# A change to a kernel

A Trainium2 kernel in raw Bass. Each change is traced through the code before it is run; then its result is given, and at the end why.

## The inputs

From the reference program:

~~~python
D_MODEL = 1024
BATCH = 1
SEQ = 1024
DEPTH = 1
DEC_BATCH = 8
DEC_SEQ = 1
PAST_LEN = 8192
PAGE_SIZE = 128
E_CONV = D_MODEL
E_POOL = D_MODEL
CONV_WIDTH = 31
CONV_BUF = CONV_WIDTH - 1
POOL_WINDOWS = (2, 4, 8, 16)
N_POOL_GROUPS = len(POOL_WINDOWS)
POOL_GROUP = E_POOL // N_POOL_GROUPS
POOL_BUF = max(POOL_WINDOWS) - 1
N_BRANCH = 2
D_IN = 3 * E_CONV + 2 * E_POOL + N_BRANCH * D_MODEL
RMS_EPS = 1e-6
LN_EPS = 1e-5
kernel_name = "conv_pool_gated_hybrid_step"
_drawn_inputs = setup_inputs
def setup_inputs(seed: int = 0) -> dict:
    key = jax.random.key(seed)
    ks = jax.random.split(key, 24)
    f32 = jnp.float32
    nrm = lambda k, s, sc: jax.random.normal(k, s, f32) * sc
    return {
        "x_prompt": nrm(ks[0], (BATCH, SEQ, D_MODEL), 1.0),
        "x_sample": nrm(ks[1], (DEC_BATCH, DEC_SEQ, D_MODEL), 1.0),
        "state_conv": nrm(ks[2], (DEPTH, DEC_BATCH, CONV_BUF, E_CONV), 1.0),
        "state_pool": nrm(ks[3], (DEPTH, DEC_BATCH, POOL_BUF, E_POOL), 1.0),
        "c_prompt": nrm(ks[4], (BATCH, D_MODEL), 1.0),
        "c_sample": nrm(ks[5], (DEC_BATCH, D_MODEL), 1.0),
        "w_ada": nrm(ks[6], (DEPTH, D_MODEL, 3 * D_MODEL), 0.5 * D_MODEL ** -0.5),
        "b_ada": nrm(ks[7], (DEPTH, 3 * D_MODEL), 0.01),
        "g_norm": 1.0 + nrm(ks[8], (DEPTH, D_MODEL), 0.02),
        "w_in": nrm(ks[9], (DEPTH, D_MODEL, D_IN), D_MODEL ** -0.5),
        "w_dw": nrm(ks[10], (DEPTH, CONV_WIDTH, E_CONV), CONV_WIDTH ** -0.5),
        "b_dw": nrm(ks[11], (DEPTH, E_CONV), 0.01),
        "ln_g": 1.0 + nrm(ks[12], (DEPTH, E_CONV), 0.02),
        "ln_b": nrm(ks[13], (DEPTH, E_CONV), 0.01),
        "w_a_out": nrm(ks[14], (DEPTH, E_CONV, D_MODEL), E_CONV ** -0.5),
        "w_grp": nrm(ks[15], (DEPTH, N_POOL_GROUPS, POOL_GROUP, POOL_GROUP), POOL_GROUP ** -0.5),
        "pool_scale": 1.0 + nrm(ks[16], (DEPTH, E_POOL), 0.1),
        "w_b_out": nrm(ks[17], (DEPTH, E_POOL, D_MODEL), E_POOL ** -0.5),
        "w_out": nrm(ks[18], (DEPTH, D_MODEL, D_MODEL), D_MODEL ** -0.5),
        "g_final": 1.0 + nrm(ks[19], (D_MODEL,), 0.02),
    }
def setup_inputs(seed=0):
    import zlib
    import numpy as np
    out = dict(_drawn_inputs(seed))
    spreads = {}
    factors = {'b_ada': 4.135,
     'g_norm': 2.839,
     'b_dw': 8.0,
     'ln_g': 8.0,
     'ln_b': 8.0,
     'pool_scale': 5.896,
     'g_final': 2.836}
    for name, (base, spread) in spreads.items():
        noise = np.random.default_rng([zlib.crc32(name.encode()), seed]).standard_normal(out[name].shape)
        drawn = base * np.exp(spread * noise) if base else spread * noise
        out[name] = __import__('jax').numpy.asarray(drawn.astype(out[name].dtype))
    for name, factor in factors.items():
        out[name] = (out[name] * factor).astype(out[name].dtype)
    return out
~~~

## The kernel

This version passes the check below. Parts that the changes do not touch are left out, as marked.

~~~python
from contextlib import ExitStack
import concourse.bass as bass
from concourse import mybir
F32 = mybir.dt.float32
F32R = mybir.dt.float32r
ACT = mybir.ActivationFunctionType
ALU = mybir.AluOpType
AX_X = mybir.AxisListType.X
P = 128
D = 1024
SEQ = 1024
NSAMP = 8
TOK = SEQ + NSAMP
CHUNKS = 3
CW = TOK // CHUNKS
KT = D // P
# ... lines 17 to 19 left out
POOL_MAX = 16
POOL_BUF = POOL_MAX - 1
DOUBLINGS = 4
NMOD = 1 + NSAMP
ADA_CHUNK = 512
ADA_BLOCKS = ADA_CHUNK // P
QUAD = 32
QUADS = P // QUAD
QCOLS = TOK // QUADS
TOKBS = 4
TOKB = CW // TOKBS
RMS_EPS = 1e-6
LN_EPS = 1e-5
HALF = TOK // 2
HALVES = (slice(0, HALF), slice(HALF, TOK))
QW = HALF // 2
KH = KT // 2
FORM_COLS = KH * P
RAW_SLOTS = 5
# ... lines 39 to 45 stand in the diff
    ("pool_in", 1), ("pool_z", 1), ("merge_b", 0), ("merge_a", 1), ("conv_z", 1), ("glu_gate", 2),
    ("glu_value", 2), ("pool_in", 2), ("pool_z", 2), ("merge_b", 1), ("conv_z", 2), ("merge_a", 2),
# ... lines 48 to 51 left out
N = len(PAIR_ORDER)
PAIR_OF = {pair: n for n, pair in enumerate(PAIR_ORDER)}
MIX_IN = {3: (0, 0), 4: (0, 1), 9: (1, 0), 10: (1, 1), 16: (2, 0), 17: (2, 1), 23: (3, 0), 24: (3, 1)}
# ... lines 55 to 62 stand in the diff
OUT_AT = {item: i for i, item in enumerate(OUT_ITEMS)}
FIRST_STRASSEN = JOB_OUT + 2
# ... lines 65 to 67 left out
def item_table():
    items = [(form, 0) for form in ("P1", "P5", "P6", "P2", "P7")]
    for n in range(1, N):
        if n in MIX_IN:
            items += [("P1", n), ("P3", n - 1), ("P4", n - 1), ("P6", n), ("MIX", n), ("P7", n), ("P2", n), ("P5", n)]
        else:
            items += [("P1", n), ("P3", n - 1), ("P6", n), ("P4", n - 1), ("P7", n), ("P5", n), ("P2", n)]
    return items + [("P4", N - 1), ("P3", N - 1)]
# ... lines 76 to 83 stand in the diff
T_OF = {"P6": 0, "P7": 1, "P5": 2, "P4": 3}
def act_output_table():
    done = {}
    for q, (form, n) in enumerate(ITEMS):
# ... lines 88 to 124 left out
    form, n = ITEMS[slot - 1]
# ... lines 126 to 128 left out
    if form in ("P5", "P3"):
# ... lines 130 to 195 left out
LAST_ORDER = [0, 2, 1]
B_HI = [0, 1, 2, 3, 8, 9, 10, 11]
B_LO = [4, 5, 6, 7, 12, 13, 14, 15]
# ... lines 199 to 205 stand in the diff
    with ExitStack() as ctx:
        base = (nc.sbuf_base + 31) // 32 * 32
        def at(name, shape, dt, offset):
            return nc.alloc_sbuf_tensor_at(name, [P] + shape, dt, offset=offset)
        ROW = TOK * 4
        zone_h = base
        zone_g = zone_h + 2 * KT * ROW
        zone_b = zone_g + 2 * KT * ROW
        zone_rest = zone_b + KT * ROW + 448
        hr = at("hr", [2 * KT, TOK], F32R, zone_h)
        hf = at("hf", [2 * KT, TOK], F32, zone_h)
        gr = at("gr", [2 * KT, TOK], F32R, zone_g)
        gf = at("gf", [2 * KT, TOK], F32, zone_g)
        bf = at("bf", [KT, TOK], F32, zone_b)
        br = at("br", [KT, TOK], F32R, zone_b)
        tr = at("tr", [4, 2, KH, HALF], F32R, zone_g)
        tf = at("tf", [4, 2, KH, HALF], F32, zone_g)
# ... lines 223 to 239 left out
        raw5 = place("raw5", [RAW_SLOTS, FORM_COLS], F32)
        w_raw = at("w_raw", [2, KT * P], F32, zone_rest)
# ... lines 242 to 244 left out
        w_hi = at("w_hi", [2, KT * P], F32R, pool_at)
        w_lo = at("w_lo", [2, KT * P], F32R, pool_at + 2 * KT * P * 4)
# ... lines 247 to 250 left out
        pool_s1 = place("pool_s1", [POOL_MAX + SEQ], F32)
# ... lines 252 to 262 left out
        ada_b = place("ada_b", [6, ADA_BLOCKS], F32)
        c_act = place("c_act", [KT, QUAD], F32)
        pick = place("pick", [NMOD], F32)
        mod = place("mod", [6, ADA_BLOCKS, NMOD], F32)
        one = place("one", [1], F32)
        eps = place("eps", [3], F32)
        ones = one[:].broadcast_to([P, P])
# ... lines 270 to 280 stand in the diff
        x_rstd = stage_hi[:, 0, 0:QCOLS]
# ... lines 282 to 284 left out
        ps8 = ctx.enter_context(nc.psum_tensor("ps8", [P, 8, 512], F32))
        ps = ps8[:, 0:6, :].rearrange("p (s c) t -> p s c t", s=2)
        aux = ps8[:, 6:8, :]
        def ps_job(s):
            return ps[:, s % 2, :, 0:CW]
        def bank_a(n):
# ... lines 291 to 296 stand in the diff
            kind = PAIR_ORDER[n][0]
# ... lines 298 to 304 left out
        def out_t(form, part, full=False):
            j = T_OF[form]
# ... lines 307 to 320 stand in the diff
            if q >= LAST:
# ... lines 322 to 335 left out
        def cols(c):
            return slice(c * CW, (c + 1) * CW)
        def sem(name):
            return ctx.enter_context(nc.semaphore(name))
# ... lines 340 to 345 left out
        raw_full = [sem("raw_full0"), sem("raw_full1")]
        first_half_loaded = [sem("first_half_loaded0"), sem("first_half_loaded1")]
        raw_loaded = [sem(f"raw_loaded{i}") for i in range(RAW_SLOTS)]
# ... lines 349 to 351 left out
        sigb_loaded = [sem(f"sigb_loaded{i}") for i in range(4)]
# ... lines 353 to 359 stand in the diff
# ... lines 360 to 382 left out
        t_summed = sem("t_summed")
        t_hi_done = sem("t_hi_done")
        t_lo_done = sem("t_lo_done")
        gate_done = sem("gate_done")
        gate_rows_ready = sem("gate_rows_ready")
        gate_turned = sem("gate_turned")
        gate_ready = sem("gate_ready")
        w_hi_done = sem("w_hi_done")
        w_lo_done = sem("w_lo_done")
        pe_done = sem("pe_done")
        act_evac = sem("act_evac")
        sum_first = [sem(f"sum_first{i}") for i in range(6)]
        sum_copied = [sem("sum_copied0"), sem("sum_copied1")]
        sum_added = [sem("sum_added0"), sem("sum_added1")]
        item_hi = sem("item_hi")
        item_lo = sem("item_lo")
        item_done = sem("item_done")
        seeded = sem("seeded")
        u2_ready = sem("u2_ready")
        u3_ready = sem("u3_ready")
        c11_out = sem("c11_out")
        c12_out = sem("c12_out")
        c21_out = sem("c21_out")
        c22_out = sem("c22_out")
# ... lines 407 to 412 left out
        dve_evac = sem("dve_evac")
# ... lines 414 to 420 left out
        b_lo_done = sem("b_lo_done")
# ... lines 422 to 426 left out
        y_var_done = sem("y_var_done")
# ... lines 428 to 432 left out
        a_lo_done = sem("a_lo_done")
        m_full = sem("m_full")
        m_hi_done = sem("m_hi_done")
        m_lo_done = sem("m_lo_done")
# ... lines 437 to 449 left out
        def _(sp):
# ... lines 451 to 544 left out
            def load_main(s):
                if s < JOB_B + 4:
# ... lines 547 to 553 stand in the diff
            for k in range(2, 4):
                sp.wait_ge(stage_free[k], 16 * len(STORES))
            sp.dma_start(hf[:, KT:KT + 2, :], t["sig_b"][:, 0:2]).then_inc(sigb_loaded[0], 16)
# ... lines 557 to 572 left out
            sp.dma_start(hf[:, 0:KT, :], t["silu_z"]).then_inc(siluz_loaded, 16)
            for s in range(JOB_B + 6, JOB_A + 2):
# ... lines 575 to 591 stand in the diff
            def load_out_item(i):
# ... lines 593 to 599 left out
                if form == "P1":
                    source = t["w_main"][tile][:, lower]
                elif form == "P2":
                    source = t["w_main"][tile][:, upper]
                elif form == "P4":
                    source = t["w_main"][tile + 1][:, upper]
                else:
# ... lines 607 to 613 stand in the diff
            sp.wait_ge(x_new_ready, 1)
# ... lines 615 to 620 left out
            load_x(5)
# ... lines 622 to 633 stand in the diff
                sp.dma_start(t["y"][:, m0:m1, columns], hf[:, KT + m0:KT + m1, columns]).then_inc(out_stored, 16)
            sp.wait_ge(out_stored, 16 * len(OUT_PARTS))
# ... lines 636 to 642 stand in the diff
            return t["w_sums"][2 * c:2 * c + 2, n].rearrange("a p c -> p a c")
# ... lines 644 to 694 left out
        def _(pe):
# ... lines 696 to 801 left out
            def block_product(q, bank, x_hi, x_lo, n_k=KH, start=False):
                wh, wl = ring(q)
                for k in range(n_k):
                    w_cols = slice(k * P, (k + 1) * P)
                    for c in range(2):
                        t_cols = slice(c * QW, (c + 1) * QW)
                        nc.tensor.matmul(bank[:, c, :], wh[:, w_cols], x_hi[:, k, t_cols], start=start and k == 0, stop=False,
                                         skip_group_check=True)
                        nc.tensor.matmul(bank[:, c, :], wh[:, w_cols], x_lo[:, k, t_cols], start=False, stop=False,
                                         skip_group_check=True)
                    for c in range(2):
                        t_cols = slice(c * QW, (c + 1) * QW)
                        last = nc.tensor.matmul(bank[:, c, :], wl[:, w_cols], x_hi[:, k, t_cols], start=False, stop=(k == n_k - 1),
                                                skip_group_check=True)
                return last
# ... lines 817 to 862 left out
            def job(s_par, hi, lo, after_k=None, before_k=None):
                for k in range(KT):
                    if before_k:
                        before_k(k)
                    last = k_step(s_par, k, slice(k * P, (k + 1) * P), hi[k], lo[k], KT)
                    if after_k:
                        after_k(k)
                last.then_inc(pe_done, 1)
# ... lines 871 to 888 left out
            def job_pairs(first, count, hi, lo):
                for s in range(first, first + count):
                    pe.wait_ge(w_lo_done, lo_count(s))
                    pe.wait_ge(dve_evac, s - 1 - JOB_B)
                    job(s % 2, hi, lo)
# ... lines 894 to 920 left out
            def single(s, hi, lo, before_k=None):
                pe.wait_ge(w_lo_done, lo_count(s))
                pe.wait_ge(dve_evac, s - 1 - JOB_B)
                job(s % 2, hi, lo, before_k=before_k)
            def gate_chunk(n):
                pe.wait_ge(gate_loaded, 16 * (n + 1))
                for k in range(KT):
                    last = modulation_product(aux[:, n, :], k, gate_raw)
                last.then_inc(gate_done, 1)
            def gate_turn(n):
# ... lines 931 to 951 stand in the diff
                if form == "P1":
                    pe.wait_ge(dve_evac, FIRST_STRASSEN - 1 + (n - OUT_A) - JOB_B)
                    block_product(OUT_SPLIT + i, bank_a(n), gr[:, 0:KH, HALVES[0]], gr[:, KT:KT + KH, HALVES[0]], start=True).then_inc(item_done, 1)
# ... lines 955 to 1020 left out
        def _(act):
            def split_hi(slot, n, loaded):
                act.wait_ge(raw_full[slot], loaded)
                nc.scalar.activation(w_hi[:, slot, 0:n], w_raw[:, slot, 0:n], ACT.Copy).then_inc(w_hi_done, 1)
# ... lines 1025 to 1089 left out
            def item_split(q):
                n = item_columns(q)
                if q < 2:
                    act.wait_ge(pe_done, 3)
                elif q < 6:
# ... lines 1095 to 1106 stand in the diff
                act.wait_ge(pe_done, s + 1)
# ... lines 1108 to 1140 left out
            def b_split_hi(e):
                if e < 6:
                    act.wait_ge(b_loaded[e], 16)
                    nc.scalar.activation(gr[:, B_HI[e], :], gf[:, B_LO[e], :], ACT.Copy).then_inc(b_hi_done, 1)
# ... lines 1145 to 1150 stand in the diff
                act.wait_ge(item_done, slot)
# ... lines 1152 to 1187 left out
                if slot in POOL_HI_AT:
                    g, x = POOL_HI_AT[slot]
                    act.wait_ge(p_ready, 2 * g + x + 1)
# ... lines 1191 to 1201 stand in the diff
                    b_split_hi(1)
# ... lines 1203 to 1205 left out
            store_tile(N - 1, 0)
# ... lines 1207 to 1213 stand in the diff
            for c in range(CHUNKS):
                act.wait_ge(mean_done, c + 1)
                nc.scalar.activation(row_mean[:, cols(c)], aux[:, c % 2, 0:CW], ACT.Copy).then_inc(mean_ready, 1)
            for e in range(KT):
                if e == 5:
                    split_for(JOB_B + 1)
# ... lines 1220 to 1225 stand in the diff
            def silu_y(e):
# ... lines 1227 to 1232 left out
            for e in range(KT):
                act.wait_ge(a_full, e + 1)
                nc.scalar.activation(br[:, e, :], full_a, ACT.Copy).then_inc(a_hi_done, 1)
                if e in (1, 3, 5):
                    split_for(JOB_B + 4 + e // 2)
# ... lines 1238 to 1251 stand in the diff
                nc.scalar.activation(square, row, ACT.Square).then_inc(x_new_squared, 1)
                act.wait_ge(x_new_squared, n + 1)
                nc.scalar.activation(row, row, ACT.Copy, scale=vecs[:, G_FINAL, m:m + 1]).then_inc(x_new_scaled, 1)
            def tile_square(n, m):
                if n >= 2:
# ... lines 1257 to 1273 stand in the diff
            out_t_hi("P7", 2)
# ... lines 1275 to 1280 left out
            item_split(OUT_SPLIT + 3)
# ... lines 1282 to 1288 stand in the diff
                    nc.scalar.activation(halves(u2_out), bank_a(n), ACT.Copy).then_inc(u2_ready, 1)
# ... lines 1290 to 1321 left out
        def _(dve):
            v = nc.vector
            links = [0]
            def link(ins):
                links[0] += 1
                ins.then_inc(dve_chain, 1)
                dve.wait_ge(dve_chain, links[0])
# ... lines 1329 to 1331 left out
            def wide(ap, n):
                return ap.unsqueeze(2).broadcast_to([P, ap.shape[1], n])
# ... lines 1334 to 1416 left out
            def item_lo_part(q):
                n = item_columns(q)
                dve.wait_ge(item_hi, q + 1)
                hi, lo = ring(q)
                v.tensor_tensor(lo[:, 0:n], raw5[:, raw_slot(q), 0:n], hi[:, 0:n].bitcast(F32), ALU.subtract).then_inc(item_lo, 1)
# ... lines 1422 to 1518 left out
            def tap(g, x):
# ... lines 1520 to 1528 left out
                ins = v.scalar_tensor_tensor(out=y, in0=conv_u[:, x, k:k + SEQ], scalar=par_all[:, g, x, k:k + 1], in1=y,
# ... lines 1530 to 1577 left out
                b_split_lo(e)
# ... lines 1579 to 1585 stand in the diff
                dve.wait_ge(pe_done, s + 1)
                dve.wait_ge(sigb_loaded[m // 2], 16)
                row = hf[:, KT + m, :]
# ... lines 1589 to 1615 left out
            for e in range(KT):
# ... lines 1617 to 1622 left out
                link(v.tensor_tensor(hr[:, e, :], full_a, br[:, e, :].bitcast(F32), ALU.subtract))
# ... lines 1624 to 1645 stand in the diff
                    w = min(CW, SEQ - c * CW)
                    last = v.scalar_tensor_tensor(out=hf[:, KT + m, c * CW:c * CW + w], in0=ps[:, (JOB_OUT + m) % 2, c, 0:w],
                                                  scalar=gate[:, 0:1], in1=x_res(m)[:, c * CW:c * CW + w], op0=ALU.mult, op1=ALU.add)
                if c1 == CHUNKS:
                    xs = hf[:, KT + m, SEQ:TOK]
                    link(v.tensor_tensor(xs, ps[:, (JOB_OUT + m) % 2, CHUNKS - 1, CW - NSAMP:CW], gate[:, 1:NMOD], ALU.mult))
# ... lines 1652 to 1658 stand in the diff
                dve.wait_ge(xres_loaded[m], 16)
# ... lines 1660 to 1672 left out
            def out_result(i):
                form, n = OUT_ITEMS[i]
                m = OUT_TILE[n]
                landed = 16 * (m // 2 + 1)
# ... lines 1677 to 1683 stand in the diff
                                           in1=halves(x_res(m)[:, first]), op0=ALU.mult, op1=ALU.add).then_inc(c11_out, 1)
# ... lines 1685 to 1752 left out
            def last_sum(c, tiles):
                for j in tiles:
                    dve.wait_ge(x_new_squared, KT - 2 + 2 * c + j + 1)
                    columns = cols(LAST_ORDER[c])
                    ins = v.tensor_tensor(sq_sum[:, columns], sq_sum[:, columns], bf[:, KT - 1 - j, columns], ALU.add)
# ... lines 1758 to 1792 left out
def kernel(**inputs):
# ... lines 1794 to 1815 left out
    ada_b = b_ada[order].reshape(6, ADA_BLOCKS, P).transpose(2, 0, 1)
# ... lines 1817 to 1844 left out
    for k, shape in outs.items():
# ... lines 1846 to 1852 stand in the diff
        return x.transpose(2, 1, 0).reshape(x.shape[2], D)
# ... lines 1854 to 1859 left out
~~~

## The check

Each version is built for the chip and then run in the instruction-level simulator with its race detector on. The run must end, and the outputs must be finite and agree with the reference within bounds. A version can fail by a data race, a semaphore race, a deadlock, NaN or inf, wrong values, a read of memory that it has not written, or a refusal by the build. The simulator fills memory that was never written with NaN and refuses most reads of bytes that still belong to an earlier tile.

## Change 1, to the kernel above

~~~diff
--- before.py
+++ after.py
@@ -39,7 +39,9 @@
 FIRST_JOBS = [("glu_gate", 0), ("glu_gate", 1), ("glu_value", 0), ("glu_value", 1)]
 JOB_B = len(FIRST_JOBS)
 JOB_A = JOB_B + KT
-JOB_OUT = JOB_A + KT
+PLAIN_A = 3
+JOB_A_LAST = JOB_A + PLAIN_A
+JOB_OUT = JOB_A_LAST + 1
 JOBS = JOB_OUT + KT
 PAIR_ORDER = [
     ("pool_in", 0), ("pool_z", 0), ("merge_a", 0), ("conv_z", 0), ("glu_gate", 1), ("glu_value", 1),
@@ -55,8 +57,13 @@
 FIRST_PAIR_BLOCK = len(FIRST_JOBS)
 MAIN_B = FIRST_PAIR_BLOCK + 2 * N
 MIX_WIDTH = 2 * P
-SUM_CHUNKS = N // 2 + 1
-OUT_A, OUT_B = N, N + 1
+SUM_CHUNKS = N // 2 + 2
+A_A, A_B, OUT_A, OUT_B = range(N, N + 4)
+A_TILE = {A_A: PLAIN_A, A_B: PLAIN_A + 2}
+A_ITEMS = [("P1", A_A), ("P1", A_B), ("P6", A_A), ("P2", A_A), ("P7", A_A), ("P5", A_A), ("P6", A_B), ("P4", A_A), ("P3", A_A),
+           ("P2", A_B), ("P7", A_B), ("P5", A_B), ("P4", A_B), ("P3", A_B)]
+A_AT = {item: i for i, item in enumerate(A_ITEMS)}
+M_ORDER = [0, 1, 2, 4, 3, 6, 5, 7]
 OUT_TILE = {OUT_A: 2, OUT_B: 4}
 OUT_ITEMS = [("P1", OUT_A), ("P1", OUT_B), ("P6", OUT_A), ("P2", OUT_A), ("P7", OUT_A), ("P5", OUT_A), ("P4", OUT_A), ("P3", OUT_A),
              ("P6", OUT_B), ("P2", OUT_B), ("P7", OUT_B), ("P5", OUT_B), ("P4", OUT_B), ("P3", OUT_B)]
@@ -76,8 +83,9 @@
 ITEMS = item_table()
 LAST = len(ITEMS)
 AT = {item: q for q, item in enumerate(ITEMS)}
-OUT_LAST = LAST + len(OUT_ITEMS)
-OUT_SPLIT = LAST + 4
+A_SPLIT = LAST + 4
+OUT_SPLIT = A_SPLIT + len(A_ITEMS)
+A_LAST = LAST + len(A_ITEMS)
 OUT_T_LO = ["P6", "P7", "P5", "P4"]
 SUM_OF = {"P5": 0, "P6": 1, "P7": 2, "P3": 3}
 SUMS_ADDED = {"P5": 32, "P7": 32, "P6": 48, "P3": 64}
@@ -199,7 +207,13 @@
 N_PAR = CONV_W + 2
 N_POOLC = DOUBLINGS + 1 + 2 * POOL_MAX
 def lo_count(s):
-    return 2 + s + 1 if s < JOB_B else s + 1
+    if s < JOB_B:
+        return 2 + s + 1
+    return s + 1 if s < JOB_A_LAST else s + 2
+def main_tile(s):
+    if s < JOB_A_LAST:
+        return MAIN_B + s - JOB_B
+    return MAIN_B + 2 * KT - 1 if s == JOB_A_LAST else MAIN_B + 2 * KT + s - JOB_OUT
 def raw_count(s):
     return 16 * (s // 2 + 1) if s < JOB_B else 16 * (s // 2)
 def build(nc, t):
@@ -270,11 +284,13 @@
         minus_gate = place("minus_gate", [2, ADA_BLOCKS], F32)
         assert cursor[0] <= nc.sbuf_usable_end, (cursor[0], nc.sbuf_usable_end)
         ada_rows = at("ada_rows", [2, ADA_CHUNK], F32, zone_h + (2 * KT - 2) * ROW)
-        gate_raw = at("gate_raw", [KT, ADA_CHUNK], F32, zone_g + 4 * ROW)
+        gate_raw = at("gate_raw", [KT, ADA_CHUNK], F32, zone_g + 12 * ROW)
         gate_rows = at("gate_rows", [ADA_CHUNK], F32, ext_at)
         out_tr = [at("out_tr_h", [2, 2, KH, HALF], F32R, zone_h), at("out_tr_b", [2, 2, KH, HALF], F32R, zone_b)]
         out_tf = [at("out_tf_h", [2, 2, KH, HALF], F32, zone_h), at("out_tf_b", [2, 2, KH, HALF], F32, zone_b)]
         u2_out, u3_out = row_mean[:, 0:HALF], row_mean[:, HALF:TOK]
+        u2_a = {A_A: u2_out, A_B: pool_s1[:, 0:HALF]}
+        u3_a = {A_A: u3_out, A_B: pool_s1[:, HALF:TOK]}
         sq_tile = pool_s1[:, 0:TOK]
         stage = [stage_lo[:, 0, :], stage_lo[:, 1, :], stage_hi[:, 0, :], stage_hi[:, 1, :]]
         sq_sum = stage_hi[:, 0, :]
@@ -291,6 +307,8 @@
             return ps8[:, n % 2 * 2:n % 2 * 2 + 2, 0:QW]
         bank_b = ps8[:, 4:6, 0:QW]
         bank_c = ps8[:, 6:8, 0:QW]
+        bank_a_of = {A_A: ps8[:, 4:6, 0:QW], A_B: ps8[:, 2:4, 0:QW]}
+        bank_b_of_a = ps8[:, 0:2, 0:QW]
         def halves(ap):
             return ap.rearrange("p (c t) -> p c t", c=2)
         def row_of(n, x):
@@ -307,14 +325,16 @@
             return (out_tf if full else out_tr)[j // 2][:, j % 2, part]
         def x_res(m):
             return stage_lo[:, m % 2, :] if m < KT - 2 else hf[:, m - (KT - 2), :]
+        def sig_a_row(m):
+            return stage[m % 4]
         def raw_slot(q):
-            return (q - OUT_SPLIT) % 4 if q >= OUT_SPLIT else q % RAW_SLOTS
+            if q >= OUT_SPLIT:
+                return (q - OUT_SPLIT) % 4
+            return (q - A_SPLIT + 2) % 4 if q >= A_SPLIT else q % RAW_SLOTS
         def raw_landed(q):
-            if q < OUT_SPLIT:
-                return 16 * (q // RAW_SLOTS + 1)
-            return 16 * (len(range(raw_slot(q), OUT_SPLIT, RAW_SLOTS)) + (q - OUT_SPLIT) // 4 + 1)
+            return 16 * sum(raw_slot(p) == raw_slot(q) for p in range(q + 1))
         def ring(q):
-            if q >= OUT_SPLIT:
+            if q >= A_SPLIT:
                 s, half = raw_slot(q) // 2, raw_slot(q) % 2
                 cols_ = slice(half * FORM_COLS, (half + 1) * FORM_COLS)
                 return w_hi[:, s, cols_], w_lo[:, s, cols_]
@@ -353,7 +373,7 @@
         y_loaded = [sem(f"y_loaded{i}") for i in range(4)]
         siluz_loaded = sem("siluz_loaded")
         eye_loaded = sem("eye_loaded")
-        siga_loaded = [sem("siga_loaded0"), sem("siga_loaded1")]
+        siga_loaded = [sem(f"siga_loaded{i}") for i in range(4)]
         xres_loaded = [sem("xres_loaded0"), sem("xres_loaded1")]
         xlast_loaded = [sem("xlast_loaded0"), sem("xlast_loaded1")]
         stage_free = [sem(f"stage_free{i}") for i in range(4)]
@@ -547,7 +567,7 @@
                     sp.wait_ge(item_lo, LAST + 4)
                 else:
                     sp.wait_ge(w_lo_done, lo_count(s - 2))
-                sp.dma_start(w_raw[:, s % 2, :], t["w_main"][MAIN_B + s - JOB_B]).then_inc(raw_full[s % 2], 16)
+                sp.dma_start(w_raw[:, s % 2, :], t["w_main"][main_tile(s)]).then_inc(raw_full[s % 2], 16)
             sp.wait_ge(item_done, LAST)
             load_main(JOB_B + 2)
             load_main(JOB_B + 3)
@@ -575,17 +595,58 @@
                 load_main(s)
             sp.wait_ge(p_ready, 2 * PAIRS)
             sp.dma_start(eye_end[:], t["eye"]).then_inc(eye_loaded, 16)
+            def load_sig_a(m):
+                sp.dma_start(sig_a_row(m), t["sig_a"][:, m]).then_inc(siga_loaded[m % 4], 16)
+            def load_a_item(i):
+                form, n = A_ITEMS[i]
+                if i < 4:
+                    sp.wait_ge(w_lo_done, lo_count(JOB_A + 1 + i // 2))
+                else:
+                    sp.wait_ge(item_lo, A_SPLIT + i - 3)
+                tile = MAIN_B + KT + A_TILE[n]
+                q = A_SPLIT + i
+                if form == "P1":
+                    source = t["w_main"][tile][:, lower]
+                elif form == "P2":
+                    source = t["w_main"][tile][:, upper]
+                elif form == "P4":
+                    source = t["w_main"][tile + 1][:, upper]
+                else:
+                    sp.wait_ge(sum_added[n // 2 % 2], 64 * (n // 4) + SUMS_ADDED[form])
+                    source = t["w_sums"][n, SUM_OF[form]]
+                sp.dma_start(raw5[:, raw_slot(q), :], source).then_inc(raw_loaded[raw_slot(q)], 16)
+            sp.wait_ge(b_lo_done, KT)
+            load_sig_a(0)
+            load_sig_a(1)
             sp.wait_ge(pe_done, JOB_A)
-            sp.dma_start(gf[:, KT:KT + 2, :], t["sig_a"][:, 0:2]).then_inc(siga_loaded[0], 16)
             sp.dma_start(gate_raw[:], t["w_ada"][4]).then_inc(gate_loaded, 16)
             load_main(JOB_A + 2)
-            sp.dma_start(gf[:, KT + 2:2 * KT, :], t["sig_a"][:, 2:KT]).then_inc(siga_loaded[1], 16)
-            load_main(JOB_A + 3)
-            load_main(JOB_A + 4)
+            sp.wait_ge(y_var_done, CHUNKS)
+            load_sig_a(2)
+            sp.wait_ge(a_lo_done, KT)
+            load_sig_a(3)
+            load_a_item(0)
+            load_a_item(1)
             sp.wait_ge(gate_done, 1)
             sp.dma_start(gate_raw[:], t["w_ada"][5]).then_inc(gate_loaded, 16)
-            for s in range(JOB_A + 5, FIRST_STRASSEN):
-                load_main(s)
+            load_a_item(2)
+            load_a_item(3)
+            sp.wait_ge(m_full, 1)
+            load_sig_a(4)
+            sp.wait_ge(m_full, 2)
+            load_sig_a(5)
+            load_a_item(4)
+            load_a_item(5)
+            sp.wait_ge(m_full, 3)
+            load_sig_a(6)
+            for i in range(6, len(A_ITEMS)):
+                load_a_item(i)
+            sp.wait_ge(item_lo, A_SPLIT + 12)
+            sp.dma_start(w_raw[:, 0, :], t["w_main"][main_tile(JOB_OUT)]).then_inc(raw_full[0], 16)
+            sp.wait_ge(m_full, M_ORDER.index(3) + 1)
+            load_sig_a(7)
+            sp.wait_ge(item_lo, A_SPLIT + 14)
+            sp.dma_start(w_raw[:, 1, :], t["w_main"][main_tile(JOB_A_LAST)]).then_inc(raw_full[1], 16)
             def load_x(m):
                 landed = xres_loaded if m < KT - 2 else xlast_loaded
                 sp.dma_start(x_res(m), t["x_t"][:, m]).then_inc(landed[m % 2], 16)
@@ -607,7 +668,10 @@
                     sp.wait_ge(sum_added[n // 2 % 2], 64 * (n // 4) + SUMS_ADDED[form])
                     source = t["w_sums"][n, SUM_OF[form]]
                 sp.dma_start(raw5[:, raw_slot(q), :], source).then_inc(raw_loaded[raw_slot(q)], 16)
+            sp.wait_ge(m_full, M_ORDER.index(4) + 1)
             load_x(0)
+            load_main(JOB_OUT + 1)
+            sp.wait_ge(m_full, M_ORDER.index(5) + 1)
             load_x(1)
             for i in range(4):
                 load_out_item(i)
@@ -622,12 +686,12 @@
             sp.wait_ge(x_new_ready, 4)
             load_x(4)
             sp.wait_ge(item_lo, OUT_SPLIT + 12)
-            sp.dma_start(w_raw[:, 1, :], t["w_main"][MAIN_B + JOBS - 1 - JOB_B]).then_inc(raw_full[1], 16)
-            sp.wait_ge(item_done, LAST + OUT_AT["P6", OUT_B] + 1)
+            sp.dma_start(w_raw[:, 1, :], t["w_main"][main_tile(JOBS - 1)]).then_inc(raw_full[1], 16)
+            sp.wait_ge(item_done, A_LAST + OUT_AT["P6", OUT_B] + 1)
             load_x(6)
             load_x(7)
             sp.wait_ge(item_lo, OUT_SPLIT + 14)
-            sp.dma_start(w_raw[:, 0, :], t["w_main"][MAIN_B + JOBS - 2 - JOB_B]).then_inc(raw_full[0], 16)
+            sp.dma_start(w_raw[:, 0, :], t["w_main"][main_tile(JOBS - 2)]).then_inc(raw_full[0], 16)
             for n, (c, m0, m1) in enumerate(OUT_PARTS):
                 sp.wait_ge(y_out_ready, n + 1)
                 columns = cols(LAST_ORDER[c])
@@ -636,7 +700,10 @@
             sp.wait_ge(conv_state_stored, 32 * PAIRS)
             sp.wait_ge(pool_state_stored, 32 * PAIRS)
         def sum_inputs(c):
-            first = FIRST_PAIR_BLOCK + 4 * c if c < N // 2 else MAIN_B + 2 * KT + OUT_TILE[OUT_A]
+            if c < N // 2:
+                first = FIRST_PAIR_BLOCK + 4 * c
+            else:
+                first = MAIN_B + KT + A_TILE[A_A] if c == A_A // 2 else MAIN_B + 2 * KT + OUT_TILE[OUT_A]
             tiles0, tiles1 = (t["w_main"][first + x:first + 4:2].rearrange("a p c -> p a c") for x in range(2))
             return tiles0[:, :, 0:FORM_COLS], tiles0[:, :, FORM_COLS:], tiles1[:, :, 0:FORM_COLS], tiles1[:, :, FORM_COLS:]
         def sum_output(c, n):
@@ -931,21 +998,64 @@
                 pe.wait_ge(gate_rows_ready, n + 1)
                 modulation_turn(aux[:, n, :], gate_rows).then_inc(gate_turned, 1)
             single(JOB_A, a_hi, a_lo, before_k=lambda k: pe.wait_ge(a_lo_done, k + 1))
-            job_pairs(JOB_A + 1, 2, a_hi, a_lo)
             gate_chunk(0)
-            single(JOB_A + 3, a_hi, a_lo)
+            single(JOB_A + 1, a_hi, a_lo)
             gate_turn(0)
             gate_chunk(1)
-            single(JOB_A + 4, a_hi, a_lo)
+            single(JOB_A + 2, a_hi, a_lo)
             gate_turn(1)
-            single(JOB_A + 5, a_hi, a_lo)
-            job_pairs(JOB_A + 6, 2, a_hi, a_lo)
+            def a_t_product(i, form, n, bank, start=False):
+                j = T_OF[form]
+                if n == A_A:
+                    pe.wait_ge(t_lo_done, 4 + OUT_T_LO.index(form) + 1)
+                block_product(A_SPLIT + i, bank, tr[:, j, 0], tr[:, j, 1], start=start).then_inc(item_done, 1)
+            for i, (form, n) in enumerate(A_ITEMS):
+                pe.wait_ge(item_lo, A_SPLIT + i + 1)
+                if form == "P1":
+                    pe.wait_ge(dve_evac, JOB_A + 2 + (n - A_A) - JOB_B)
+                    block_product(A_SPLIT + i, bank_a_of[n], br[:, 0:KH, HALVES[0]], hr[:, 0:KH, HALVES[0]], start=True).then_inc(item_done, 1)
+                if form == "P2":
+                    pe.wait_ge(seeded, n + 1)
+                    block_product(A_SPLIT + i, bank_b_of_a, br[:, KH:KT, HALVES[0]], hr[:, KH:KT, HALVES[0]]).then_inc(item_done, 1)
+                if form == "P3":
+                    pe.wait_ge(c22_out, n + 1)
+                    block_product(A_SPLIT + i, bank_c, br[:, KH:KT, HALVES[1]], hr[:, KH:KT, HALVES[1]]).then_inc(item_done, 1)
+                if form == "P6":
+                    pe.wait_ge(seeded, n + 1)
+                    a_t_product(i, form, n, bank_a_of[n])
+                if form == "P7":
+                    pe.wait_ge(u2_ready, n + 1)
+                    a_t_product(i, form, n, bank_a_of[n])
+                if form == "P4":
+                    pe.wait_ge(u3_ready, n + 1)
+                    a_t_product(i, form, n, bank_a_of[n])
+                if form == "P5":
+                    pe.wait_ge(c12_out, n)
+                    pe.wait_ge(gate_ready, 2)
+                    a_t_product(i, form, n, bank_c, start=True)
+            def last_a(k):
+                if k in (0, KH):
+                    pe.wait_ge(w_lo_done, lo_count(JOB_A_LAST) - 1 + k // KH)
+            pe.wait_ge(c21_out, A_B + 1)
+            job(JOB_A_LAST % 2, a_hi, a_lo, before_k=last_a)
             m_hi, m_lo = [gr[:, k, :] for k in range(KT)], [gr[:, KT + k, :] for k in range(KT)]
-            single(JOB_OUT, m_hi, m_lo, before_k=lambda k: pe.wait_ge(m_lo_done, k + 1))
+            pe.wait_ge(w_lo_done, lo_count(JOB_OUT))
+            pe.wait_ge(c11_out, A_B + 1)
+            for i, k in enumerate(M_ORDER):
+                pe.wait_ge(m_lo_done, i + 1)
+                w_cols = slice(k * P, (k + 1) * P)
+                for c in range(CHUNKS):
+                    out = ps[:, JOB_OUT % 2, c, 0:CW]
+                    nc.tensor.matmul(out, w_hi[:, JOB_OUT % 2, w_cols], m_hi[k][:, cols(c)], start=(i == 0), stop=False)
+                    nc.tensor.matmul(out, w_hi[:, JOB_OUT % 2, w_cols], m_lo[k][:, cols(c)], start=False, stop=False)
+                for c in range(CHUNKS):
+                    last = nc.tensor.matmul(ps[:, JOB_OUT % 2, c, 0:CW], w_lo[:, JOB_OUT % 2, w_cols], m_hi[k][:, cols(c)],
+                                            start=False, stop=(i == KT - 1))
+            last.then_inc(pe_done, 1)
             single(JOB_OUT + 1, m_hi, m_lo)
             def out_t_product(i, bank, form, n, start=False):
                 if n == OUT_A:
-                    pe.wait_ge(t_lo_done, 4 + OUT_T_LO.index(form) + 1)
+                    pe.wait_ge(t_lo_done, 8 + OUT_T_LO.index(form) + 1)
                 block_product(OUT_SPLIT + i, bank, out_t(form, 0), out_t(form, 1), start=start).then_inc(item_done, 1)
             for i, (form, n) in enumerate(OUT_ITEMS):
                 pe.wait_ge(item_lo, OUT_SPLIT + i + 1)
@@ -1095,12 +1205,16 @@
                     act.wait_ge(pe_done, 4)
                 elif q < LAST:
                     act.wait_ge(item_done, q - 3)
+                elif q < A_SPLIT:
+                    act.wait_ge(item_done, AT["MIX", max(MIX_IN)] + 1)
+                elif q < A_SPLIT + 4:
+                    act.wait_ge(pe_done, JOB_A + 2 + (q - A_SPLIT) // 2)
                 elif q < OUT_SPLIT:
-                    act.wait_ge(item_done, AT["MIX", max(MIX_IN)] + 1)
+                    act.wait_ge(item_done, LAST + q - A_SPLIT - 3)
                 elif q < OUT_SPLIT + 4:
                     act.wait_ge(pe_done, JOB_OUT + (q - OUT_SPLIT) // 2 + 1)
                 else:
-                    act.wait_ge(item_done, LAST + q - OUT_SPLIT - 3)
+                    act.wait_ge(item_done, A_LAST + q - OUT_SPLIT - 3)
                 act.wait_ge(raw_loaded[raw_slot(q)], raw_landed(q))
                 nc.scalar.activation(ring(q)[0][:, 0:n], raw5[:, raw_slot(q), 0:n], ACT.Copy).then_inc(item_hi, 1)
             for s in range(2):
@@ -1145,6 +1259,10 @@
                 else:
                     act.wait_ge(mix_out, 2 * PAIRS)
                     nc.scalar.activation(gr[:, B_HI[e], :], stage_lo[:, e - 6, :], ACT.Copy).then_inc(b_hi_done, 1)
+            def first_sums(c):
+                a21 = sum_inputs(c)[2]
+                act.dma_start(sum_output(c, 0), a21).then_inc(sum_first[(c - 2) % 6], 16)
+                act.dma_start(sum_output(c, 2), a21).then_inc(sum_first[(c - 2) % 6], 16)
             for slot in range(1, LAST + 1):
                 form, n = ITEMS[slot - 1]
                 kind = PAIR_ORDER[n][0]
@@ -1191,11 +1309,8 @@
                     nc.scalar.activation(pool_p[:, x, :], sig[:, x, :], ACT.Copy).then_inc(p_hi_done, 1)
                 if slot in TAP0_AT:
                     tap0(*TAP0_AT[slot])
-                if form == "P1" and n % 2 == 0 and n // 2 + 2 < SUM_CHUNKS:
-                    c = n // 2 + 2
-                    a21 = sum_inputs(c)[2]
-                    act.dma_start(sum_output(c, 0), a21).then_inc(sum_first[(c - 2) % 6], 16)
-                    act.dma_start(sum_output(c, 2), a21).then_inc(sum_first[(c - 2) % 6], 16)
+                if form == "P1" and n % 2 == 0 and n // 2 + 2 < SUM_CHUNKS - 1:
+                    first_sums(n // 2 + 2)
                 if slot == LAST - 2:
                     b_split_hi(0)
                 if slot == LAST - 1:
@@ -1207,7 +1322,7 @@
             for e in range(3, KT):
                 b_split_hi(e)
             def split_for(s):
-                if s + 2 < FIRST_STRASSEN:
+                if s + 2 < JOB_A_LAST:
                     act.wait_ge(pe_done, s + 1)
                     split_hi(s % 2, KT * P, raw_count(s + 2))
             split_for(JOB_B)
@@ -1220,6 +1335,7 @@
                 act.wait_ge(y_centred, e + 1)
                 nc.scalar.activation(hf[:, e, :], bf[:, e, :], ACT.Square).then_inc(y_squared, 1)
             split_for(JOB_B + 2)
+            first_sums(SUM_CHUNKS - 1)
             for c in range(CHUNKS):
                 act.wait_ge(y_var_done, c + 1)
                 nc.scalar.activation(row_rstd[:, cols(c)], aux[:, c % 2, 0:CW], ACT.Sqrt, bias=eps[:, 1:2]).then_inc(y_std_ready, 1)
@@ -1238,14 +1354,67 @@
                 if e + 2 < KT:
                     silu_y(e + 2)
             split_for(JOB_B + 7)
-            for m in range(KT):
-                if m in (3, 4):
-                    n = m - 3
-                    act.wait_ge(gate_done, n + 1)
-                    nc.scalar.activation(gate_rows[:], aux[:, n, :], ACT.Copy).then_inc(gate_rows_ready, 1)
-                split_for(JOB_A + m)
-                act.wait_ge(m_full, m + 1)
+            def gate_out(n):
+                act.wait_ge(gate_done, n + 1)
+                nc.scalar.activation(gate_rows[:], aux[:, n, :], ACT.Copy).then_inc(gate_rows_ready, 1)
+            def a_t_hi(form, count):
+                act.wait_ge(t_summed, 4 + count)
+                nc.scalar.activation(tr[:, T_OF[form], 0], tf[:, T_OF[form], 1], ACT.Copy).then_inc(t_hi_done, 1)
+            def a_seed(n):
+                act.wait_ge(item_done, LAST + A_AT["P1", n] + 1)
+                if n == A_A:
+                    act.wait_ge(dve_evac, JOB_A + PLAIN_A - JOB_B)
+                else:
+                    act.wait_ge(c11_out, n)
+                nc.scalar.activation(bank_b_of_a, bank_a_of[n], ACT.Copy).then_inc(seeded, 1)
+            def m_split_hi(m):
+                act.wait_ge(m_full, M_ORDER.index(m) + 1)
+                act.wait_ge(item_done, LAST + A_AT["P6" if m < KH else "P7", A_B] + 1)
                 nc.scalar.activation(gr[:, m, :], hf[:, KT + m, :], ACT.Copy).then_inc(m_hi_done, 1)
+            def late_split(s, n, items):
+                act.wait_ge(item_done, LAST + items)
+                act.wait_ge(raw_full[s % 2], raw_count(s))
+                nc.scalar.activation(w_hi[:, s % 2, n], w_raw[:, s % 2, n], ACT.Copy).then_inc(w_hi_done, 1)
+            a_t_hi("P5", 1)
+            split_for(JOB_A)
+            gate_out(0)
+            a_t_hi("P6", 2)
+            item_split(A_SPLIT)
+            item_split(A_SPLIT + 1)
+            gate_out(1)
+            item_split(A_SPLIT + 2)
+            item_split(A_SPLIT + 3)
+            a_t_hi("P7", 3)
+            for i, (form, n) in enumerate(A_ITEMS):
+                act.wait_ge(item_done, LAST + i + 1)
+                if (form, n) == ("P1", A_A):
+                    a_seed(A_A)
+                if form == "P6":
+                    nc.scalar.activation(halves(u2_a[n]), bank_a_of[n], ACT.Copy).then_inc(u2_ready, 1)
+                if form == "P7":
+                    nc.scalar.activation(halves(u3_a[n]), bank_a_of[n], ACT.Copy).then_inc(u3_ready, 1)
+                if (form, n) == ("P2", A_A):
+                    a_seed(A_B)
+                if i + 4 < len(A_ITEMS):
+                    item_split(A_SPLIT + i + 4)
+                if i == 0:
+                    a_t_hi("P4", 4)
+                if (form, n) == ("P2", A_B):
+                    for m in range(PLAIN_A):
+                        m_split_hi(m)
+                if (form, n) == ("P5", A_B):
+                    m_split_hi(4)
+                    m_split_hi(3)
+                if (form, n) == ("P4", A_B):
+                    late_split(JOB_A_LAST, slice(0, FORM_COLS), 13)
+                if (form, n) == ("P3", A_B):
+                    late_split(JOB_A_LAST, slice(FORM_COLS, KT * P), 14)
+            late_split(JOB_OUT, slice(0, KT * P), 12)
+            m_split_hi(6)
+            m_split_hi(5)
+            m_split_hi(7)
+            act.wait_ge(pe_done, JOB_OUT)
+            split_hi((JOB_OUT + 1) % 2, KT * P, raw_count(JOB_OUT + 1))
             def final_square(n, m, t0, t1, square):
                 row = hf[:, KT + m, t0:t1]
                 act.wait_ge(x_new_ready, n + 1)
@@ -1257,17 +1426,17 @@
                     act.wait_ge(x_new_added, n - 1)
                 final_square(n, m, 0, TOK, sq_tile if n else sq_sum)
             def out_t_hi(form, count):
-                act.wait_ge(t_summed, 4 + count)
+                act.wait_ge(t_summed, 8 + count)
                 nc.scalar.activation(out_t(form, 0), out_t(form, 1, full=True), ACT.Copy).then_inc(t_hi_done, 1)
             def out_seed(n):
-                act.wait_ge(item_done, LAST + OUT_AT["P1", n] + 1)
+                act.wait_ge(item_done, A_LAST + OUT_AT["P1", n] + 1)
                 if n == OUT_A:
                     act.wait_ge(dve_evac, FIRST_STRASSEN - JOB_B)
                 else:
                     act.wait_ge(c11_out, n)
                 nc.scalar.activation(bank_b, bank_a(n), ACT.Copy).then_inc(seeded, 1)
             def last_hi(slot, n, items):
-                act.wait_ge(item_done, LAST + items)
+                act.wait_ge(item_done, A_LAST + items)
                 act.wait_ge(raw_full[slot], raw_count(FIRST_STRASSEN + slot))
                 nc.scalar.activation(w_hi[:, slot, n], w_raw[:, slot, n], ACT.Copy).then_inc(w_hi_done, 1)
             out_t_hi("P5", 1)
@@ -1282,7 +1451,7 @@
             out_seed(OUT_A)
             tile_square(1, 1)
             for i, (form, n) in enumerate(OUT_ITEMS):
-                act.wait_ge(item_done, LAST + i + 1)
+                act.wait_ge(item_done, A_LAST + i + 1)
                 if form == "P6":
                     if n == OUT_B:
                         act.wait_ge(c12_out, n)
@@ -1579,7 +1748,7 @@
             row_add(0)
             row_add(1)
             def split_for(s):
-                if s + 2 < FIRST_STRASSEN:
+                if s + 2 < JOB_A_LAST:
                     split_lo(s % 2, KT * P, lo_count(s + 2))
             def merge_b(m):
                 s = JOB_B + m
@@ -1624,22 +1793,109 @@
                 dve.sem_inc(a_lo_done, 1)
             merge_b(7)
             split_for(JOB_B + 7)
-            for m in range(KT):
-                s = JOB_A + m
+            def merge_a(m, s):
                 dve.wait_ge(pe_done, s + 1)
-                dve.wait_ge(siga_loaded[min(m // 2, 1)], 16)
-                t_row, m_row = gf[:, KT + m, :], hf[:, KT + m, :]
+                dve.wait_ge(siga_loaded[m % 4], 16 * (m // 4 + 1))
+                t_row, m_row = sig_a_row(m), hf[:, KT + m, :]
                 v.tensor_tensor(by_chunk(t_row), ps_job(s), by_chunk(t_row), ALU.mult).then_inc(dve_evac, 1)
                 dve.wait_ge(dve_evac, s + 1 - JOB_B)
                 v.tensor_tensor(m_row, t_row, m_row, ALU.add).then_inc(m_full, 1)
-                split_for(s)
-                dve.wait_ge(m_hi_done, m + 1)
-                v.tensor_tensor(gr[:, KT + m, :], m_row, gr[:, m, :].bitcast(F32), ALU.subtract).then_inc(m_lo_done, 1)
-                if m in (4, 5):
-                    n = m - 4
-                    dve.wait_ge(gate_turned, n + 1)
-                    v.tensor_tensor(mod[:, 4 + n, :, :], aux[:, n, 0:ADA_BLOCKS * NMOD].rearrange("p (j n) -> p j n", j=ADA_BLOCKS),
-                                    wide(ada_b[:, 4 + n, :], NMOD), ALU.add).then_inc(gate_ready, 1)
+            def m_split_lo(m):
+                i = M_ORDER.index(m)
+                dve.wait_ge(m_hi_done, i + 1)
+                dve.wait_ge(item_done, LAST + A_AT["P5" if m < KH else "P4", A_B] + 1)
+                v.tensor_tensor(gr[:, KT + m, :], hf[:, KT + m, :], gr[:, m, :].bitcast(F32), ALU.subtract).then_inc(m_lo_done, 1)
+            def gate_modulation(n):
+                dve.wait_ge(gate_turned, n + 1)
+                v.tensor_tensor(mod[:, 4 + n, :, :], aux[:, n, 0:ADA_BLOCKS * NMOD].rearrange("p (j n) -> p j n", j=ADA_BLOCKS),
+                                wide(ada_b[:, 4 + n, :], NMOD), ALU.add).then_inc(gate_ready, 1)
+            def a_t_lo(form, count):
+                dve.wait_ge(t_hi_done, 4 + count)
+                j = T_OF[form]
+                v.tensor_tensor(tr[:, j, 1], tf[:, j, 1], tr[:, j, 0].bitcast(F32), ALU.subtract).then_inc(t_lo_done, 1)
+            def late_lo(s, n, count):
+                dve.wait_ge(w_hi_done, count)
+                v.tensor_tensor(w_lo[:, s % 2, n], w_raw[:, s % 2, n], w_hi[:, s % 2, n].bitcast(F32), ALU.subtract).then_inc(w_lo_done, 1)
+            def a_result(i):
+                form, n = A_ITEMS[i]
+                m = A_TILE[n]
+                first, second = HALVES
+                if form not in ("P2", "P5", "P4", "P3"):
+                    return
+                dve.wait_ge(item_done, LAST + i + 1)
+                if form == "P2":
+                    dve.wait_ge(siga_loaded[m % 4], 16 * (m // 4 + 1))
+                    row = sig_a_row(m)[:, first]
+                    v.tensor_tensor(halves(row), bank_b_of_a, halves(row), ALU.mult).then_inc(c11_out, 1)
+                if form == "P5":
+                    dve.wait_ge(u3_ready, n + 1)
+                    v.scalar_tensor_tensor(out=halves(u3_a[n]), in0=bank_c, scalar=-1.0, in1=halves(u3_a[n]),
+                                           op0=ALU.mult, op1=ALU.subtract).then_inc(c22_out, 1)
+                    dve.wait_ge(c22_out, n + 1)
+                    dve.wait_ge(siga_loaded[(m + 1) % 4], 16 * ((m + 1) // 4 + 1))
+                    row = sig_a_row(m + 1)[:, second]
+                    link(v.tensor_tensor(row, u3_a[n], row, ALU.mult))
+                if form == "P4":
+                    row = sig_a_row(m + 1)
+                    v.scalar_tensor_tensor(out=halves(row[:, first]), in0=bank_a_of[n], scalar=-1.0, in1=halves(row[:, first]),
+                                           op0=ALU.mult, op1=ALU.mult).then_inc(c21_out, 1)
+                    if n == A_B:
+                        late_lo(JOB_A_LAST, slice(0, FORM_COLS), lo_count(JOB_A_LAST) - 1)
+                    dve.wait_ge(c21_out, n + 1)
+                    v.tensor_tensor(hf[:, KT + m + 1, :], row, hf[:, KT + m + 1, :], ALU.add).then_inc(m_full, 1)
+                if form == "P3":
+                    dve.wait_ge(u2_ready, n + 1)
+                    v.tensor_tensor(halves(u2_a[n]), bank_c, halves(u2_a[n]), ALU.add).then_inc(c12_out, 1)
+                    dve.wait_ge(c12_out, n + 1)
+                    row = sig_a_row(m)
+                    link(v.tensor_tensor(row[:, second], u2_a[n], row[:, second], ALU.mult))
+                    dve.wait_ge(c11_out, n + 1)
+                    v.tensor_tensor(hf[:, KT + m, :], row, hf[:, KT + m, :], ALU.add).then_inc(m_full, 1)
+            at1, at2, at3, at4 = (tf[:, T_OF[form], 1] for form in ("P5", "P6", "P7", "P4"))
+            full12, full22 = tf[:, T_OF["P7"], 0], tf[:, T_OF["P7"], 1]
+            lower_k, upper_k = slice(0, KH), slice(KH, KT)
+            first, second = HALVES
+            link(v.tensor_tensor(full12, br[:, lower_k, second].bitcast(F32), hr[:, lower_k, second].bitcast(F32), ALU.add))
+            link(v.tensor_tensor(at1, br[:, lower_k, first].bitcast(F32), full12, ALU.subtract))
+            link(v.tensor_tensor(at1, at1, hr[:, lower_k, first].bitcast(F32), ALU.add))
+            dve.sem_inc(t_summed, 1)
+            merge_a(0, JOB_A)
+            split_for(JOB_A)
+            link(v.tensor_tensor(full22, br[:, upper_k, second].bitcast(F32), hr[:, upper_k, second].bitcast(F32), ALU.add))
+            link(v.scalar_tensor_tensor(out=at2, in0=at1, scalar=-1.0, in1=full22, op0=ALU.mult, op1=ALU.subtract))
+            dve.sem_inc(t_summed, 1)
+            merge_a(1, JOB_A + 1)
+            item_lo_part(A_SPLIT)
+            item_lo_part(A_SPLIT + 1)
+            dve.wait_ge(gate_done, 2)
+            link(v.scalar_tensor_tensor(out=at4, in0=at2, scalar=-1.0, in1=br[:, upper_k, first].bitcast(F32), op0=ALU.mult, op1=ALU.subtract))
+            link(v.tensor_tensor(at3, full22, full12, ALU.subtract))
+            dve.sem_inc(t_summed, 1)
+            a_t_lo("P6", 2)
+            merge_a(2, JOB_A + 2)
+            item_lo_part(A_SPLIT + 2)
+            item_lo_part(A_SPLIT + 3)
+            for n in range(2):
+                gate_modulation(n)
+            a_t_lo("P7", 3)
+            a_t_lo("P5", 1)
+            link(v.tensor_tensor(at4, at4, hr[:, upper_k, first].bitcast(F32), ALU.subtract))
+            dve.sem_inc(t_summed, 1)
+            for i in range(len(A_ITEMS)):
+                a_result(i)
+                if i + 4 < len(A_ITEMS):
+                    item_lo_part(A_SPLIT + i + 4)
+                if i == 1:
+                    a_t_lo("P4", 4)
+            late_lo(JOB_A_LAST, slice(FORM_COLS, KT * P), lo_count(JOB_A_LAST))
+            for m in range(PLAIN_A):
+                m_split_lo(m)
+            late_lo(JOB_OUT, slice(0, KT * P), lo_count(JOB_OUT))
+            for m in M_ORDER[PLAIN_A:-1]:
+                m_split_lo(m)
+            merge_a(KT - 1, JOB_A_LAST)
+            m_split_lo(KT - 1)
+            late_lo(JOB_OUT + 1, slice(0, KT * P), lo_count(JOB_OUT + 1))
             def new_x(m, c0, c1):
                 gate = mod[:, 4 + m // 4, m % 4, :]
                 for c in range(c0, c1):
@@ -1652,7 +1908,7 @@
                     last = v.tensor_tensor(xs, xs, x_res(m)[:, SEQ:TOK], ALU.add)
                 return last
             def out_t_lo(form, count):
-                dve.wait_ge(t_hi_done, 4 + count)
+                dve.wait_ge(t_hi_done, 8 + count)
                 v.tensor_tensor(out_t(form, 1), out_t(form, 1, full=True), out_t(form, 0).bitcast(F32), ALU.subtract).then_inc(t_lo_done, 1)
             def plain_x(m):
                 dve.wait_ge(pe_done, JOB_OUT + m + 1)
@@ -1677,7 +1933,7 @@
                 first, second = HALVES
                 if form not in ("P2", "P5", "P4", "P3"):
                     return
-                dve.wait_ge(item_done, LAST + i + 1)
+                dve.wait_ge(item_done, A_LAST + i + 1)
                 if form == "P2":
                     dve.wait_ge(xres_loaded[0], landed)
                     v.scalar_tensor_tensor(out=halves(hf[:, KT + m, first]), in0=bank_b, scalar=mod[:, 4 + m // 4, m % 4, 0:1],
@@ -1846,7 +2102,7 @@
         t[k] = nc.dram_tensor(k, shape, F32, kind="ExternalOutput").ap()
     for k in ("y_conv", "sig_a", "sig_b", "silu_z", "b"):
         t[k] = nc.dram_tensor(k, [P, KT, TOK], F32, kind="Internal").ap()
-    t["w_sums"] = nc.dram_tensor("w_sums", [N + 2, 4, P, FORM_COLS], F32, kind="Internal").ap()
+    t["w_sums"] = nc.dram_tensor("w_sums", [N + 4, 4, P, FORM_COLS], F32, kind="Internal").ap()
     build(nc, t)
     r = run_bass_kernel_spmd(nc, [sent], core_ids=[0]).results[0]
     def rows(x):
~~~

### Trace

1. Hunks in order.
- Job constants: JOB_B=4, JOB_A=12, JOB_A_LAST=15, JOB_OUT=16, JOBS=24.
- Pair tables: A_A, A_B (tiles 3/4 and 5/6), 14 A_ITEMS, M_ORDER. A_SPLIT=LAST+4, OUT_SPLIT 14 later.
- lo_count, main_tile; gate_raw to zone_g+12 ROW; u2_a/u3_a on row_mean and pool_s1; bank_a_of (banks 4-5 and 2-3), bank_b_of_a (0-1); sig_a in the four stage rows; raw_slot, raw_landed, ring; four siga_loaded.
- SP: sig_a and A item loads, w_raw loads for jobs 15-17.
- Sums: one more chunk, w_sums N+4.
- PE: A_ITEMS, job 15, JOB_OUT in M_ORDER.
- ACT: item_split waits, first_sums, a_t_hi, a_seed, m_split_hi, late_split.
- DVE: merge_a, a_result, a_t_lo, m_split_lo, late_lo. Output stage counts move by 4 (t) and 14 (items).

2. Job counters. PE runs jobs 12, 13, 14 (`pe_done` 15), the items, then job 15 (16), 16 (17), 17 (18). `dve_evac` is 11 after merge_a(2) and 12 after `merge_a(KT - 1, JOB_A_LAST)`, whose own wait is 15+1-4=12. `single(JOB_OUT + 1)` waits 17-1-4=12. OUT's P1 waits 18-1+0-4=13, and job 16's evacuation makes 13. These counts agree.

3. Weight counters. `lo_count(14)`=15; job 15 is split in halves, 16 and 17, and lo_count(15)=17; lo_count(16)=18, lo_count(17)=19. `last_a` waits 16 at k=0 and 17 at k=4. ACT gives w_hi halves, then JOB_OUT, in the same order as DVE. raw_full: slot 1 gets job 13 (96), 15 (112), 17 (128), 19's count (144); slot 0 gets 14 (112), 16 (128), 18's count (144). Each equals 16*(s//2).

4. Does the item ring overrun job weights? Item i uses slot (i+2)%4, so items 0 and 1 take w_hi[1], items 2 and 3 w_hi[0]. Loads of 0,1 wait lo_count(13), of 2,3 lo_count(14). Splits wait `pe_done` 14 and 15, i.e. jobs 13 and 14 finished. Item i≥4 loads at item_lo A_SPLIT+i-3 and splits at item_done LAST+i-3, so item i-4 is past. Items 10 and 11 are in slots 0 and 1, closed by item_lo+12 and item_done+12 before JOB_OUT; items 12 and 13 in slots 2 and 3, closed by +13 and +14 before job 15. Closed.

5. gate_raw: 8*512*4=16384 bytes, within rows 12-15 (4*4128=16512). That is tr's j=3. Its first DVE writer there is at4, after `dve.wait_ge(gate_done, 2)`. The load waits pe_done JOB_A, so the b rows have been read. full12 (rows 4-5), at1 (10-11) and at2 (2-3) miss it.

6. T operands. t_summed goes 5 (P5), 6 (P6), 7 (P7), 8 (P4); ACT takes them in that order. DVE makes lows as P6, P7, P5, P4, the order of OUT_T_LO, so t_lo_done 5..8 matches PE. Could a low overwrite at1 or at2 while still needed? at2 reads at1 and at4 reads at2 before any a_t_lo. P7's high overwrites full12 only after t_summed 7, after at3 has read it. Closed.

7. PSUM. N: 7 kinds by 4 less the two of FIRST_JOBS gives 26, so A_A=26. P1 A_A (banks 4-5) waits dve_evac 10, job 13 out; P1 A_B (2-3) waits 11, job 14 out. The seed by ACT into banks 0-1 waits 11. P2 then accumulates without start: the Trainium skill's PSUM page says ScalarE writes leave has_written alone and a later matmul adds where the bit is set. Job 14 wrote columns 0-343 of banks 0-1, covering 0-257, so it adds. For A_B the seed waits c11_out 27. bank_c P5 waits gate_ready 2 (aux read done) and c12_out n; P3 waits c22_out. Job 15 (banks 3-5) waits c21_out 28; JOB_OUT (0-2) waits c11_out 28 too. The same page's rule that engines collide per bank and quadrant is met.

8. Who owns the bytes of m's splits? High rows 0-3 lie on P6's T, and wait P6 A_B done; 4-7 on P7's. Low rows 8-11 wait P5, 12-15 wait P4. m_full order by DVE is 0, 1, 2, 4 (P4 A_A), 3 (P3 A_A), 6, 5, 7: M_ORDER. ACT's and DVE's split orders both follow it, as does JOB_OUT's k loop, with start at i==0 and stop at i==7.

9. sig_a rows. Rows m and m+4 share a stage row and semaphore. Load 4 waits m_full 1, 5 waits 2, 6 waits 3, 7 waits M_ORDER.index(3)+1=5. The second wait value is 32. load_x(0) waits m_full 4 (m=4 finished), load_x(1) waits 7 (m=5 finished). The first loads wait b_lo_done KT, y_var_done and a_lo_done; the intervening users of the stage rows are in left-out lines, so this rests partly on those guards.

10. Deadlock question: DVE in P4 A_B waits for w_hi_done 16 inside `late_lo`. ACT gives it at i=12, needing the load of job 15. SP needs item_lo A_SPLIT+14, which DVE reaches at i=9, and m_full 5, reached at i=8. ACT's item_split(13) at i=9 needs only item 9 done. PE's P3 A_B needs c22_out 28, given at i=11. merge_a(7) needs pe_done 16, whose job needs lo 17, issued before it. The gate chain: ACT gate_out(1) needs item_split(0) and (1), whose loads precede the second gate load on SP; gate_chunk(1) needs gate_done 1 only, and PE job 14 needs DVE's split_for(JOB_A), before any gate_done 2 wait. gate_rows is rewritten after gate_done 2, which follows gate_turn(0) in PE order. No cycle.

11. Sums. Chunk 13 uses parity 1 with 64*6, chunk 14 parity 0 with 64*7. Chunk inputs begin at MAIN_B+11 (tiles 3-6) and MAIN_B+18. w_sums has 30 rows, the last index 29. sum_first index for c=14 is 0, shared with c=8, whose consumption precedes by many items; the adder's lines are left out, and SUM_CHUNKS feeds them.

12. u3/u2 for A_B in pool_s1: 1032 of 1040 columns. ACT writes before DVE reads (u2_ready, u3_ready); sq_tile is written only after x_new_ready, later on DVE. row_mean is rewritten for OUT_A after DVE passed A_A. Results: P5's -C-u3 and P4's -1 multiply, with at4 carried through as in the formulas, follow one sign convention.

13. Weighing: the riskiest new access is m_split_hi over tr rows, closed by the P6/P7 item_done waits, with the stage-row reuse second and partly unseen. No fault follows from the printed lines, so the forecast is a pass.

Verdict before the run: it passes the check (chance of passing: 77 in 100).

### Result

The version passed the check. It also gave the right result on a Trainium2 chip.

## Why change 1 passed

A near version read memory that it had not written, or went out of bounds:

~~~text
RuntimeError: Attempt to read data for sbuf tensor bf_53 (id: 10) accessed memory that's potentially conflicting with
  - br_54 (line 223, 
~~~

From that version to this one:

~~~diff
--- before.py
+++ after.py
@@ -1856,11 +1856,11 @@
             lower_k, upper_k = slice(0, KH), slice(KH, KT)
             first, second = HALVES
-            link(v.tensor_tensor(full12, bf[:, lower_k, second], hf[:, lower_k, second], ALU.add))
-            link(v.tensor_tensor(at1, bf[:, lower_k, first], full12, ALU.subtract))
-            link(v.tensor_tensor(at1, at1, hf[:, lower_k, first], ALU.add))
+            link(v.tensor_tensor(full12, br[:, lower_k, second].bitcast(F32), hr[:, lower_k, second].bitcast(F32), ALU.add))
+            link(v.tensor_tensor(at1, br[:, lower_k, first].bitcast(F32), full12, ALU.subtract))
+            link(v.tensor_tensor(at1, at1, hr[:, lower_k, first].bitcast(F32), ALU.add))
             dve.sem_inc(t_summed, 1)
             merge_a(0, JOB_A)
             split_for(JOB_A)
-            link(v.tensor_tensor(full22, bf[:, upper_k, second], hf[:, upper_k, second], ALU.add))
+            link(v.tensor_tensor(full22, br[:, upper_k, second].bitcast(F32), hr[:, upper_k, second].bitcast(F32), ALU.add))
             link(v.scalar_tensor_tensor(out=at2, in0=at1, scalar=-1.0, in1=full22, op0=ALU.mult, op1=ALU.subtract))
             dve.sem_inc(t_summed, 1)
@@ -1869,5 +1869,5 @@
             item_lo_part(A_SPLIT + 1)
             dve.wait_ge(gate_done, 2)
-            link(v.scalar_tensor_tensor(out=at4, in0=at2, scalar=-1.0, in1=bf[:, upper_k, first], op0=ALU.mult, op1=ALU.subtract))
+            link(v.scalar_tensor_tensor(out=at4, in0=at2, scalar=-1.0, in1=br[:, upper_k, first].bitcast(F32), op0=ALU.mult, op1=ALU.subtract))
             link(v.tensor_tensor(at3, full22, full12, ALU.subtract))
             dve.sem_inc(t_summed, 1)
@@ -1880,5 +1880,5 @@
             a_t_lo("P7", 3)
             a_t_lo("P5", 1)
-            link(v.tensor_tensor(at4, at4, hf[:, upper_k, first], ALU.subtract))
+            link(v.tensor_tensor(at4, at4, hr[:, upper_k, first].bitcast(F32), ALU.subtract))
             dve.sem_inc(t_summed, 1)
             for i in range(len(A_ITEMS)):
~~~

The easiest place to break was the new DVE sums that build the Strassen operands. `bf` and `br` are two allocations at `zone_b`, and `hf` and `hr` two at `zone_h`. Before these sums, `nc.scalar.activation(br[:, e, :], full_a, ACT.Copy)` writes the high parts under the name `br`, and `link(v.tensor_tensor(hr[:, e, :], full_a, ...))` writes the low parts under `hr`.

This version reads them as `br[:, lower_k, second].bitcast(F32)` and `hr[:, lower_k, second].bitcast(F32)`, so the reader carries the name of the last writer.

The near version read `bf[:, lower_k, second]` and `hf[:, lower_k, second]` instead. Its run stopped on a read of `bf_53` in memory potentially conflicting with `br_54`. The message is cut off, so the first `full12` sum is the likely read; a complaint about `hf` is not shown. The deciding rule comes from the check and this message: the simulator refuses most reads, under the old name, of bytes that belong to another tensor, such a DVE read among them. Both names address the same bytes, so the near version would likely compute the same values on a chip; not run.

The other risky reuse, M's rows over the T operands, is held by `act.wait_ge(item_done, LAST + A_AT["P6" if m < KH else "P7", A_B] + 1)` and its low-part twin in `m_split_lo`.

The trace in hindsight. Steps 5 to 8 and 10 carried the forecast, closing T reuse, PSUM and deadlock. No step asked under which name `br` and `hr` were written before the new sums read them, the risk the near version met.

Step 10 is false in "gate_chunk(1) needs gate_done 1 only". It waits `gate_loaded` 32; on SP that load also stands behind `load_a_item(0)` and `load_a_item(1)`, which wait `w_lo_done` 14, and on PE the chunk stands behind `gate_turn(0)`, which waits `gate_rows_ready` 1. Its "needs only item 9 done" is false too: `item_split` also waits `raw_loaded`, and `load_a_item(13)` waits `item_lo` A_SPLIT+10 and `sum_added`. No cycle follows from either.

Steps 9 and 11 rested on left-out lines; step 12's sign claim was asserted without the algebra. The pass settles the stage rows, the sums and the signs for the inputs run.

To carry over. When a change adds reads of a region allocated twice under two dtypes, check that each read uses the name that last wrote those bytes, with a bitcast for the dtype, besides checking the waits.
